# A change to a kernel

A Trainium2 kernel in Tile. Each change is traced through the code before it is run; then its result is given, and at the end why.

## The inputs

From the reference program:

~~~python
D_MODEL = 1024
BATCH = 1
SEQ = 256
DEPTH = 2
GRID_W = 64
CTX_LEN = 256
EPS = 1e-6
ROPE_BASE = 10000.0
ATTN_BLOCK = 128
A_HEADS = 4
A_DK = 128
A_DV = 128
A_WIDTH = A_HEADS * A_DK
HGRN_CHUNK = 16
B_HEADS = 4
B_HALF = 64
B_DV = 2 * B_HALF
B_WIDTH = B_HEADS * B_DV
EVEN_IN = 5 * A_WIDTH + 3 * B_WIDTH
C_HEADS = 16
C_KV_HEADS = 4
C_HEAD_DIM = 64
C_WINDOW = 128
ODD_IN = (C_HEADS + 2 * C_KV_HEADS) * C_HEAD_DIM
N_EXPERTS = 16
N_GROUPS = 4
EXPERTS_PER_GROUP = N_EXPERTS // N_GROUPS
TOP_K = 2
D_EXPERT = 1024
MOE_BLOCK = 128
N_EVEN = (DEPTH + 1) // 2
N_ODD = DEPTH // 2
F32 = jnp.float32
HEAD_DIM = 64
ATT_HEADS = D_MODEL // HEAD_DIM
ATT_WIDTH = ATT_HEADS * HEAD_DIM
ROT_DIM = HEAD_DIM // 4
ROPE_THETA = 500000.0
DILATED_PATTERNS = ((128, 1), (512, 4), (2048, 16))
MAX_REACH = 2048
Q_BLOCK = 128
SSM_WIDTH = D_MODEL // 2
SSM_GROUP = 16
SSM_GROUPS = SSM_WIDTH // SSM_GROUP
SSM_STATE = 64
POOL_WIDTH = 2 * D_MODEL
POOL_WINDOWS = (2, 4, 8, 16)
RMS_EPS = 1e-6
def setup_inputs(seed=0):
    out = dict(first_inputs(seed))
    for name, value in second_inputs(seed + 1).items():
        if name != "x":
            out[name + "_2"] = value
    return out
def setup_inputs(seed=0):
    import zlib
    import numpy as np
    out = dict(_drawn_inputs(seed))
    spreads = {}
    factors = {'hgrn_lb_logits': 8.0,
     'hgrn_onorm_g': 3.212,
     'swa_sink': 8.0,
     'ssm_a_re_2': 200.0,
     'ssm_glu_b_2': 8.0,
     'ssm_a_im_2': 33.768,
     'ssm_log_dt_2': 39.192,
     'ssm_b_re_2': 46.664,
     'ssm_b_im_2': 46.32,
     'ssm_c_re_2': 47.344,
     'ssm_c_im_2': 46.896}
    for name, (base, spread) in spreads.items():
        noise = np.random.default_rng([zlib.crc32(name.encode()), seed]).standard_normal(out[name].shape)
        drawn = base * np.exp(spread * noise) if base else spread * noise
        out[name] = __import__('jax').numpy.asarray(drawn.astype(out[name].dtype))
    for name, factor in factors.items():
        out[name] = (out[name] * factor).astype(out[name].dtype)
    return out
~~~

## The kernel

This version passes the check below. Parts that the changes do not touch are left out, as marked.

~~~python
import itertools
import math
from contextlib import ExitStack
import numpy as np
import concourse.bass as bass
import concourse.tile as tile
from concourse import mybir
from concourse._compat import with_exitstack
from concourse.bass import ds
F32 = mybir.dt.float32
F32R = mybir.dt.float32r
BF16 = mybir.dt.bfloat16
# ... lines 13 to 15 left out
OP = mybir.AluOpType
AX = mybir.AxisListType
P = 128
D = 1024
NE = 16
# ... lines 21 to 25 left out
def _consts():
# ... lines 27 to 50 left out
    cosb = np.ones((P, 256))
# ... lines 52 to 75 left out
class Kern:
    NW = 14
    NS = 3
    def __init__(self, ctx, tc, a, out, dbg=None):
        self.ctx, self.tc, self.nc, self.a, self.out, self.dbg = ctx, tc, tc.nc, a, out, dbg or {}
        nc = self.nc
        C = self.C = ctx.enter_context(tc.tile_pool(name="C", bufs=1))
        self.R = ctx.enter_context(tc.tile_pool(name="R", bufs=1))
# ... lines 84 to 91 left out
        self.K["ones"] = on
        self.ones = C.tile([P, P], F32, name="ones_f")
        nc.gpsimd.memset(self.ones, 1.0)
# ... lines 95 to 145 left out
    def wload(self, W, k0, kn, c0, cn):
        t = self.W.tile([P, 2048], F32, name="wch", tag="w")
        v = t[:, :kn * cn].rearrange("p (k c) -> p k c", k=kn)
        self.last_dma = self.nc.sync.dma_start(v, W.rearrange("(k p) c -> p k c", p=P)[:, k0:k0 + kn, c0:c0 + cn]).ins
        return v
    def split(self, v, perm=False):
# ... lines 152 to 162 left out
        else:
            self.last_h = nc.scalar.copy(h, v).ins
            self.last_l = e.tensor_tensor(l, v, h.bitcast(F32), op=OP.subtract).ins
# ... lines 166 to 179 left out
    def mm3(self, out, lh, ll, rh, rl, first, last, chk=False):
# ... lines 181 to 183 left out
        self.last_m = m(out, ll, rh, start=False, stop=last, skip_group_check=chk).ins
    def feat(self, outs, W, K, c0, x, xs, cn=512, perm=False, chk=False, it=None):
        for k, h, l in it or self.rows(W, K, c0, cn, perm):
            xh, xl = x(k)
            for i, o in enumerate(outs):
                cs = slice(i * P, (i + 1) * P)
                self.mm3(o, h[:, cs], l[:, cs], xh[:, xs], xl[:, xs], k == 0 and not (chk and i % 2), k == K - 1, chk)
    def tokm(self, outs, W, K, c0, x, ts, cn=512, chk=False):
        for k, h, l in self.rows(W, K, c0, cn):
            xh, xl = x(k)
            for i, (o, t) in enumerate(zip(outs, ts)):
                sl = slice(t * P, (t + 1) * P)
# ... lines 196 to 213 left out
    def rstd_rows(self, tiles, n, junk):
# ... lines 215 to 217 left out
        for i, x in enumerate(tiles):
            for h in range(2):
# ... lines 220 to 223 left out
                self.last_sq = nc.scalar.activation(j, src, AF.Square, accum_out=ss[:, i, h:h + 1]).ins
# ... lines 225 to 233 left out
    def row_squares(self, ss, tiles, after=None):
        for c in range(2):
            for t, x in enumerate(tiles):
                j = self.wk.tile([P, 512], F32, name="sq", tag="t2", bufs=self.t2b)
                with self.tc.issue_after(after) if after else ExitStack():
                    self.last_sq = self.nc.scalar.activation(j, x[:, c * 512:(c + 1) * 512], AF.Square, accum_out=ss[:, t, c:c + 1]).ins
# ... lines 240 to 281 left out
    def ada_group(self, layer, i, bank=False):
# ... lines 283 to 286 left out
        for k in range(8):
            w = self.wload(W, k, 1, i * 2048, 2048)
            if not bank:
                pm = ps.tile([P, 512], F32, name="pm", tag="tp", bufs=self.tpb)
            elif k == 0:
                pm = ps.tile([P, 512], F32, name="pm", tag="mm", bufs=2)
            for j in range(4):
                nc.tensor.matmul(pm[32 * j:32 * j + 32, :], self.scT[:, k, :], w[:, 0, j * 512:(j + 1) * 512],
                                 start=not bank or k == 0, stop=not bank or k == 7)
            if not bank or k == 7:
                nc.vector.tensor_tensor(M, M, pm, op=OP.add)
# ... lines 298 to 334 left out
    def ada_first(self, f):
        nc, wk, ps = self.nc, self.wk, self.ps
        W = self.a["ada_w"][0][:, :2048].rearrange("(k p) (v c) -> p k v c", p=P, v=2)
        pm = ps.tile([P, 512], F32, name="pm", tag="tp", bufs=self.tpb)
        for k in range(0, 8, 4):
# ... lines 340 to 342 left out
            for i in range(4):
                nc.tensor.matmul(pm[32 * i:32 * i + 32, :], self.scT[:, k + i, :], w[:, i].rearrange("p v c -> p (v c)"), start=k == 0, stop=k == 4)
        return pm
    def ada_first_T(self, pm, f):
        nc, wk, ps = self.nc, self.wk, self.ps
        M = wk.tile([P, 512], F32, name="M", tag="M", bufs=1)
        nc.vector.tensor_copy(M, pm)
# ... lines 350 to 356 left out
        cs = slice(2 * f, 2 * f + 2)
# ... lines 358 to 364 left out
    def norm_T(self, xs, A, B, hT, rstd, pool=False):
        dg = self.norm_rows(rstd, "dg", 1)
        for q in range(0, 8, 2):
            self.norm_evac(self.norm_turn(xs, dg, q, "tp", self.tpb), A, B, *(t[:, q:q + 2] for t in hT), q, pool)
    def norm_rows(self, rstd, tag, bufs):
        dg = self.wk.tile([P, 2, P], F32, name="dg", tag=tag, bufs=bufs)
        for i in range(2):
            self.last_dg = self.nc.vector.tensor_scalar(dg[:, i], self.ident, rstd[:, i:i + 1], None, op0=OP.mult).ins
# ... lines 373 to 379 left out
    def norm_evac(self, tp, A, B, hi, lo, q, pool):
        nc = self.nc
        t = self.wk.tile([P, 2, 256], F32, name="nt", tag="t2", bufs=self.t2b)
        for k in range(2):
            c = slice(q + k, q + k + 1)
            self.last_nt = nc.scalar.activation(t[:, k], tp[:, k].rearrange("p i c -> p (i c)"), AF.Identity, bias=B[:, c], scale=A[:, c]).ins
        nc.vector.tensor_copy(hi, t)
        e = nc.gpsimd if pool else nc.vector
        self.last_lo = e.tensor_tensor(lo, t, hi.bitcast(F32), op=OP.subtract).ins
# ... lines 389 to 393 left out
    def gain_T(self, xs, A, hT, banks, after=None):
        nc = self.nc
        for k in range(8):
# ... lines 397 to 402 left out
            with self.tc.issue_after(after) if after else ExitStack():
                self.last_nt = nc.scalar.mul(hi, src, A[:, k:k + 1]).ins
            self.last_lo = nc.vector.scalar_tensor_tensor(lo, src, A[:, k:k + 1], hi.bitcast(F32), op0=OP.mult, op1=OP.subtract).ins
    def along(self, r, tag, bufs):
# ... lines 407 to 411 left out
        nc.tensor.matmul(tp, self.ones, dg, start=True, stop=True)
# ... lines 413 to 415 left out
    def router_prep(self, layer, NT):
# ... lines 417 to 421 left out
        for r in range(nr):
# ... lines 423 to 434 left out
            nc.tensor.matmul(sp[:, r, :], self.ones, s1, start=True, stop=True)
# ... lines 436 to 438 left out
        self.NT = NT
    def router_half(self, c, lp, order):
        nc, ps, wk = self.nc, self.ps, self.wk
        cs = slice(c * 512, (c + 1) * 512)
# ... lines 443 to 445 left out
        for r in order:
            xt = wk.tile([P, 4, 256], F32, name="xrT", tag="g4", bufs=self.g4b)
            for i in range(2):
# ... lines 449 to 453 left out
                sq = nc.scalar.activation(j, X[:, cs], AF.Square, accum_out=self.rss[:, 2 * r + i, c:c + 1]).ins
                with self.tc.issue_after(sq):
                    self.last_xt = nc.scalar.copy(xt[:, :, i * P:(i + 1) * P], tp).ins
# ... lines 457 to 460 left out
    def x_gain(self):
        u = [self.W.tile([P, 2, D], F32, name="xg", tag="w") for _ in range(2)]
        self.XG = [u[t // 2][:, t % 2] for t in range(4)]
        for c in range(2):
            cs = slice(c * 512, (c + 1) * 512)
            for t in range(4):
                self.nc.gpsimd.tensor_tensor(self.XG[t][:, cs], self.X[t][:, cs], self.rows2[t // 2][:, 1, cs], op=OP.mult)
    def router_end(self, lp):
        nc, ps, wk, NT = self.nc, self.ps, self.wk, self.NT
# ... lines 470 to 476 left out
        self.rstd = self.C.tile([P, NT], F32, name="rstd", tag="rstd", bufs=1)
        nc.vector.tensor_copy(self.rstd, rs)
# ... lines 479 to 481 left out
        for r in range((NT + 1) // 2):
            l = self.lg[:, 2 * r:2 * r + 2]
            self.last_lg = nc.vector.tensor_tensor(l, l, self.SB[:, r:r + 1, :].to_broadcast([P, 2, NE]), op=OP.add).ins
        self.aff = self.C.tile([P, NT, NE], F32, name="aff", tag="aff", bufs=1)
        self.last_af = nc.scalar.activation(self.aff, self.lg, AF.Sigmoid).ins
    def layer0(self):
        nc, tc, a = self.nc, self.tc, self.a
        with ExitStack() as st:
# ... lines 490 to 511 left out
            all_ = slice(0, 512)
            self.ada_first_setup()
            for r in range(2):
                rstd = self.rstd_rows(xs[2 * r:2 * r + 2], D, [hk[1][r][:, 2 * (j // 2):2 * (j // 2) + 2, 256 * (j % 2):256 * (j % 2) + 256] for j in range(4)])
                for t in range(2):
                    nc.vector.tensor_scalar(xs[2 * r + t], xs[2 * r + t], rstd[:, t:t + 1], None, op0=OP.mult)
            def quarter(f):
                pm = self.ada_first(f)
# ... lines 520 to 527 left out
                self.ada_first_T(pm, f)
# ... lines 529 to 555 left out
            def tok_seg(c0, evac, tags="mu"):
                for f in range(2):
# ... lines 558 to 560 left out
                    for t in range(4):
                        evac(t, slice(f * 256, f * 256 + 256), o[t])
            Y = [self.R.tile([P, D], F32, name="Y", tag="big", bufs=5) for _ in range(4)]
            g = [Y[t][:, 512:] for t in range(4)]
            def ev_q(h, pm):
                s = wk.tile([P, 512], F32, name="sgq", tag="t2", bufs=self.t2b)
                nc.scalar.activation(s, pm, AF.Sigmoid)
                nc.vector.scalar_tensor_tensor(HU[h][:, 0], pm, 128 ** -0.5, s, op0=OP.mult, op1=OP.mult)
            def ev_g(t, cs, pm):
                s = wk.tile([P, 256], F32, name="sgg", tag="t2", bufs=self.t2b)
                nc.scalar.activation(s, pm, AF.Sigmoid)
                nc.vector.tensor_tensor(g[t][:, cs], pm, s, op=OP.mult)
            for h in range(4):
                ev_q(h, q0[h])
            with tc.issue_after(self.last_h), tc.issue_after(self.last_lo):
# ... lines 576 to 578 left out
            feat_seg(512, lambda h, pm: nc.scalar.activation(HU[h][:, 1], pm, AF.Sigmoid))
            v = v8(self.unit("vh"))
            tok_seg(1536, lambda t, cs, pm: nc.vector.tensor_copy(v[:, t, cs], pm))
            feat_seg(1024, lambda h, pm: nc.scalar.activation(HU[h][:, 2], pm, AF.Sigmoid))
            with tc.issue_after(self.last_h), tc.issue_after(self.last_l):
# ... lines 584 to 589 left out
            def rope_ev(dst):
                def f(h, pm):
                    nc.scalar.copy(dst[:, h], pm)
# ... lines 593 to 598 left out
            tok_seg(3584, lambda t, cs, pm: nc.scalar.copy(va[:, t, cs], pm))
# ... lines 600 to 603 left out
            for t in range(4):
                def evac(q, m, tp):
                    sl = slice(t * P, (t + 1) * P)
# ... lines 607 to 616 left out
            for c in range(2):
                cs = slice(c * 512, (c + 1) * 512)
                o = [ps.tile([P, 512], F32, name="mm", tag="mm" if c and t < 2 else "up", bufs=2 if c and t < 2 else 4) for t in range(4)]
                for k, h, l in self.rows(W2, 8, c * 512):
                    xh, xl = x(k)
                    for t in range(4):
                        ts = slice(t * P, (t + 1) * P)
# ... lines 624 to 682 left out
    def hgrn(self, HU, v, Y, S2):
# ... lines 684 to 692 left out
        for h in range(4):
            o_ps = None
            st = []
            for d in range(2):
# ... lines 697 to 704 left out
                rv = slice(None, None, -1 if d else 1)
# ... lines 706 to 758 left out
            for t in range(4):
                vt = v[:, t, h * P:(h + 1) * P]
                last = []
# ... lines 762 to 838 left out
    def route(self, NT, CB):
# ... lines 840 to 844 left out
        cmp=w.tile([P,NT*5,16],F32,name="cmp",tag="cmp",bufs=1)
        nc.gpsimd.memset(cmp,0.0)
        self_rb=self.rb.rearrange("p (g x) -> p g x",g=4)[:,None].to_broadcast([P,NT,4,4])
        with tc.issue_after(self.last_st):
            nc.vector.tensor_tensor(sel,aff.rearrange("p t (g x) -> p t g x",g=4),self_rb,op=OP.add)
        pr=w.tile([P,NT,4,6],F32,name="pr",tag="pr",bufs=1)
        nc.vector.tensor_tensor(pr[:,:,:,0:2],sel[:,:,:,0:2],sel[:,:,:,2:4],op=OP.add)
        nc.vector.tensor_tensor(pr[:,:,:,2:5],sel[:,:,:,0:3],sel[:,:,:,1:4],op=OP.add)
        nc.vector.tensor_tensor(pr[:,:,:,5:6],sel[:,:,:,0:1],sel[:,:,:,3:4],op=OP.add)
        nc.vector.tensor_reduce(sel5[:,:,4],pr,axis=AX.X,op=OP.max)
        s=sel5.rearrange("p t g x -> p (t g) x")
        for d in range(1,4):
            e=5*(3-d)+1
            nc.vector.tensor_tensor(cmp[:,:,d:d+e:5],s[:,:,:4-d],s[:,:,d:],op=OP.is_ge)
            nc.vector.tensor_tensor(cmp[:,:,4*d:4*d+e:5],s[:,:,d:],s[:,:,:4-d],op=OP.is_gt)
        wins=w.tile([P,NT,5,4],F32,name="wins",tag="wins",bufs=1)
        nc.vector.tensor_reduce(wins.rearrange("p t g x -> p (t g) x"),cmp.rearrange("p g (i j) -> p g i j",i=4),axis=AX.X,op=OP.add)
        gs=w.tile([P,NT,4],F32,name="gs",tag="gs",bufs=1)
        nc.vector.tensor_scalar(gs,wins[:,:,4],3.0,None,op0=OP.is_equal)
        oh=w.tile([P,2,NT,NE],F32,name="oh",tag="oh",bufs=1)
        for r in range(2):
            nc.vector.scalar_tensor_tensor(oh[:,r].rearrange("p t (g x) -> p t g x",g=4),wins[:,:,:4],3.0-r,gs[:,:,:,None].to_broadcast([P,NT,4,4]),
                                           op0=OP.is_equal,op1=OP.mult)
        gm=w.tile([P,NT],F32,name="gm",tag="gm",bufs=1)
        mk=w.tile([P,NT,NE],BF16,name="mk",tag="mk",bufs=1)
        nc.vector.tensor_tensor(mk,oh[:,0],oh[:,1],op=OP.add)
        tmp=w.tile([P,2,NT,NE],F32,name="tmpr",tag="tmpr",bufs=1)
        nc.vector.tensor_tensor(tmp,oh,aff[:,None].to_broadcast([P,2,NT,NE]),op=OP.mult)
        wts=w.tile([P,2,NT],F32,name="wts",tag="wts",bufs=1)
        pp=ps.tile([P,NT+1,NE],F32,name="pp",tag="tp",bufs=self.tpb)
        for t in range(NT):
            nc.tensor.matmul(pp[:,t,:],consts['tri'],mk[:,t,:],start=True,stop=(t==0))
            for u in range(t):
                nc.tensor.matmul(pp[:,t,:],consts['ones'],mk[:,u,:],start=False,stop=(u==t-1))
        for t in range(NT):
            nc.tensor.matmul(pp[:,NT,:],consts['ones'],mk[:,t,:],start=(t==0),stop=(t==NT-1))
        pos=w.tile([P,NT,NE],F32,name="pos",tag="pos",bufs=1)
        nc.vector.tensor_copy(pos,pp[:,:NT,:])
        cnt=w.tile([1,NE],I32,name="cnt",tag="cnt",bufs=1)
        nc.vector.tensor_copy(cnt,pp[:1,NT,:])
        mx=w.tile([1,1],F32,name="mx",tag="mx",bufs=1)
        nc.vector.tensor_reduce(mx,pp[:1,NT,:],axis=AX.X,op=OP.max)
        mxi=w.tile([1,1],I32,name="mxi",tag="mxi",bufs=1)
        nc.vector.tensor_copy(mxi,mx)
        pm=w.tile([P,NT,NE],F32,name="posm",tag="posm",bufs=1)
        nc.vector.scalar_tensor_tensor(pm,pos,1.0,mk,op0=OP.add,op1=OP.mult)
        nc.vector.tensor_scalar(pm,pm,-1.0,None,op0=OP.add)
        oh_=w.tile([P,NT,NE,CB],BF16,name="ohb",tag="ohb",bufs=1) if CB==64 else None
        ip=ps.tile([P,NE,5],F32,name="ip",tag="tp" if CB==128 else "U",bufs=self.tpb if CB==128 else 1)
        idx=w.tile([P,NE],I32,name="idx",tag="idx",bufs=1) if CB==128 else None
        tokf=w.tile([P,NE],F32,name="tokf",tag="tokf",bufs=1)
        wrow=w.tile([P,NE],F32,name="wrow",tag="wrow",bufs=1)
        mov=self.mov[:,:NT]
        def weights():
            nc.vector.tensor_reduce(wts,tmp,axis=AX.X,op=OP.add)
            nc.vector.tensor_tensor(gm,wts[:,0],wts[:,1],op=OP.add)
            nc.vector.reciprocal(gm,gm)
            nc.vector.tensor_tensor(wts,wts,gm[:,None].to_broadcast([P,2,NT]),op=OP.mult)
            we=w.tile([P,2,NT,NE],F32,name="we",tag="tmpr",bufs=1)
            nc.vector.tensor_tensor(we,oh,wts[:,:,:,None].to_broadcast([P,2,NT,NE]),op=OP.mult)
            v=we[:,0]
            nc.vector.tensor_tensor(v,v,we[:,1],op=OP.add)
            for i in range(3):
                nc.vector.tensor_copy(mov[:,:,:,2+i],v)
                if i<2:
                    nc.vector.tensor_tensor(v,v,mov[:,:,:,2+i],op=OP.subtract)
        def onehot(e):
            oc=[]
            for t in range(NT):
                o=oh_[:,t,e] if CB==64 else w.tile([P,P],BF16,name="ohs",tag="ohs",bufs=12)
                nc.vector.tensor_scalar(o,consts['iota'][:,:CB],pm[:,t,e:e+1],None,op0=OP.is_equal)
                oc.append(o)
            return oc
        def select(e,oc,cols):
            for t in range(NT):
                for p in range(0,P,CB):
                    nc.tensor.matmul(ip[p:p+CB,e,cols],oc[t],mov[:,t,e,cols],start=(t==0),stop=(t==NT-1))
        def tokens(es):
            nc.vector.tensor_reduce(tokf[:,es],ip[:,es,0:2],axis=AX.X,op=OP.add)
            if idx is not None:
# ... lines 925 to 931 stand in the diff
        R=dict(idx=idx,wts=wts,cnt=cnt,mxi=mxi,tokf=tokf,wrow=wrow,oh=oh_)
        def rest():
            weights()
            if CB==64:
                select(0,ones[0],slice(2,5))
                for e in ((1,4),(4,8),(8,16)):
                    others(*e)
            else:
                others(0,4)
            tm2=w.tile([P,2,NT,NE],F32,name="tmpq",tag="tmpr",bufs=1)
            nc.vector.tensor_tensor(tm2,oh,pos[:,None].to_broadcast([P,2,NT,NE]),op=OP.mult)
            pl=w.tile([P,2,NT],F32,name="pl",tag="pl",bufs=1)
            nc.vector.tensor_reduce(pl,tm2,axis=AX.X,op=OP.add)
            nc.vector.tensor_tensor(tm2,oh,consts['eid'][:,None,None,:].to_broadcast([P,2,NT,NE]),op=OP.mult)
            ex=w.tile([P,2,NT],F32,name="ex",tag="ex",bufs=1)
            nc.vector.tensor_reduce(ex,tm2,axis=AX.X,op=OP.add)
            inn=w.tile([P,2,NT],F32,name="inn",tag="inn",bufs=1)
            nc.vector.tensor_scalar(inn,pl,float(CB),None,op0=OP.is_lt)
            R.update(ex=ex,pl=pl,inn=inn)
        if CB==64:
            ones={0:onehot(0)}
            select(0,ones[0],slice(0,2))
            tokens(slice(0,1))
            ones[1]=onehot(1)
# ... lines 956 to 962 stand in the diff
        nc.vector.scalar_tensor_tensor(ng,ex,float(NE-self.NS),inn,op0=OP.is_lt,op1=OP.mult)
        ds_=w.tile([P,2,NT],F32,name="dsf",tag="dsf",bufs=1)
        nc.vector.scalar_tensor_tensor(ds_,ex,float(CB),pl,op0=OP.mult,op1=OP.add)
        zr=float((NE-self.NS)*CB)
        nc.vector.scalar_tensor_tensor(ds_,ds_,-zr,ng,op0=OP.add,op1=OP.mult)
        dest=w.tile([P,2,NT],I32,name="dest",tag="dest",bufs=1)
        nc.vector.tensor_scalar(dest,ds_,zr,None,op0=OP.add)
        R.update(dest=dest,others=others)
        return R
    def ffn(self, layer, NT, CB, rs, after, side=None):
        nc, tc, a = self.nc, self.tc, self.a
        wg, wu, wd = a["moe_w_gate"][layer], a["moe_w_up"][layer], a["moe_w_down"][layer]
        with ExitStack() as st:
            self.ps = ps = st.enter_context(tc.tile_pool(name="psM%d" % layer, bufs=1, space=bass.MemoryType.PSUM, reuse_waits="tile"))
            self.wk = wk = st.enter_context(tc.tile_pool(name="wkM%d" % layer, bufs=1, reuse_waits="tile"))
            big = CB == 128
            self.tpb = 2 if big else 1
            self.t2b = 2
            self.ygb = 4
            h2d = tc.dram_tile([NT * P, D], F32, name="h2d%d" % layer)
            xs = self.X[:NT]
            if big:
                yd = tc.dram_tile([(NE - self.NS) * CB + 1, D], F32, name="yd%d" % layer)
                self.xu = [self.unit("xu%d" % i, F32R).rearrange("p (b k c) -> p b k c", b=2, k=8) for i in range(2)]
# ... lines 987 to 1003 stand in the diff
                self.last_st = self.last_lg
                self.gs2 = (self.GT[layer, 0], self.ST[layer, 0])
                self.rb3 = wk.tile([P, NT, 3, P], BF16, name="rb3", bufs=1)
                rp = wk.tile([P, NT], BF16, name="rp", bufs=1)
                rr = wk.tile([P, NT], F32, name="rr", bufs=1)
                for i in range(3):
                    v = rr if i else self.rstd
                    for t in range(NT):
                        with tc.issue_after(self.last_af):
                            if i + t == 0:
                                tc.keep_in_program_order(nc.scalar.preload_act_table_set("silu_and_others"))
                            nc.scalar.mul(self.rb3[:, t, i], self.ones, v[:, t:t + 1])
                    if i < 2:
                        nc.gpsimd.tensor_copy(rp, v)
                        self.last_p = nc.gpsimd.tensor_tensor(rr, v, rp, op=OP.subtract).ins
            if big:
                tc.keep_in_program_order(nc.scalar.preload_act_table_set("silu_and_others"))
            R = self.route(NT, CB)
            g2 = {}
            def gates2():
                u = self.W.tile([P, 2, D], F32, name="g2", tag="w")
                for i, r in enumerate(sorted(set(rs))):
                    nc.sync.dma_start(u[:, i], self.md[layer][r, 3:4, :].to_broadcast([P, D]))
                    g2[r] = u[:, i]
            if not big:
                self.g2 = wk.tile([P, 512], F32, name="g2", bufs=1)
                for c in range(2):
                    with tc.issue_after(self.last_p):
                        nc.gpsimd.dma_start(self.g2[64 * c:64 * c + 64], self.md[layer][0, 3:4, c * 512:(c + 1) * 512].to_broadcast([64, 512]))
            def add(t, y):
                f = y[0]
                nc.gpsimd.tensor_tensor(f, f, y[1], op=OP.add)
                nc.gpsimd.tensor_tensor(f, f, g2[rs[t]], op=OP.mult)
                nc.gpsimd.tensor_tensor(xs[t], xs[t], f, op=OP.add)
            def add1(t, f):
                if big:
                    g = g2[rs[t]]
                else:
                    g = self.ou[0][:, D:]
                    if t == 0:
                        nc.sync.dma_start(g, self.md[layer][0, 3:4, :].to_broadcast([P, D]))
                nc.gpsimd.tensor_tensor(f, f, g, op=OP.mult)
                nc.vector.tensor_tensor(xs[t], xs[t], f, op=OP.add)
            def add_ps(t, c, o, n):
                cs = slice(c * 512, (c + 1) * 512)
                if big:
                    if n % 2 == 0:
                        self.fs = wk.tile([P, 2, 512], F32, name="fs", tag="s", bufs=1)
                    f = self.fs[:, n % 2]
                    nc.vector.tensor_tensor(f, o, g2[rs[t]][:, cs], op=OP.mult)
                    (nc.gpsimd if n % 2 else nc.vector).tensor_tensor(xs[t][:, cs], xs[t][:, cs], f, op=OP.add)
                    self.squares(t, c)
                else:
                    nc.vector.tensor_tensor(xs[t][:, cs], xs[t][:, cs], o, op=OP.add)
            if not big:
                nc.gpsimd.tensor_tensor(self.fpg, self.fpg, self.preg[:, 0], op=OP.mult)
            if big:
                self.nss = self.C.tile([P, 4, 2], F32, name="nss", tag="rss", bufs=1)
            over = lambda: self.overflow(NT, CB, wg, wu, wd, h2d, R, self.K, add1)
            if big:
                self.run_moe(NT, wg, wu, wd, h2d, yd, R, gates2, add, add_ps, over, after)
            else:
                self.run_small(NT, wg, wu, wd, R, add_ps, over, after, side)
# ... lines 1067 to 1079 stand in the diff
        x = (self.xu[0][:, 0], self.xu[0][:, 1])
        for q in range(0, 8, 4):
            self.split_evac(x[0][:, q:q + 4], x[1][:, q:q + 4], o[:, q:q + 4])
        return x
    def gather(self, CB, h2d, idx, e, slot=0):
        nc, w, ps, ident = self.nc, self.wk, self.ps, self.ident
        if CB == 128:
            u = self.xu[slot % 2]
            xh, xl = u[:, 0], u[:, 1]
            xg = w.tile([P, D], F32, name="xg", tag="xg", bufs=1)
            nc.gpsimd.indirect_dma_start(out=xg[:], out_offset=None, in_=h2d[:, :], in_offset=bass.IndirectOffsetOnAxis(ap=idx[:, e:e + 1], axis=0))
            for q in range(2):
                tp = ps.tile([P, 4, P], F32, name="tp", tag="tp", bufs=self.tpb)
                for c in range(4):
                    nc.tensor.transpose(tp[:, c, :], xg[:, (q * 4 + c) * P:(q * 4 + c + 1) * P], ident)
                self.split_evac(xh[:, q * 4:q * 4 + 4, :], xl[:, q * 4:q * 4 + 4, :], tp)
            return (xh, xl)
        xT = w.tile([P, 8, CB], F32, name="xT", tag="xT", bufs=2)
        xg = w.tile([P, 512], F32, name="xg", tag="s", bufs=2)
        nc.gpsimd.indirect_dma_start(out=xg[:], out_offset=None, in_=h2d.rearrange("t (h c) -> (t h) c", h=2), in_offset=bass.IndirectOffsetOnAxis(ap=idx[:, e:e + 1], axis=0))
        tp = ps.tile([P, 4, P], F32, name="tp", tag="tp", bufs=self.tpb)
        for c in range(4):
            nc.tensor.transpose(tp[:, c, :], xg[:, c * P:(c + 1) * P], ident)
        nc.vector.tensor_copy(xT.rearrange("p (h c) s -> p c h s", h=2), tp.rearrange("p c (h s) -> p c h s", h=2))
        return xT
    def mm(self, CB, out, x, load, mid=None):
        nc = self.nc
        for k0 in range(0, 8, 2):
            v = load(k0)
            if CB == 64 and not isinstance(v, list):
                v = [v[:, i] for i in range(2)]
            if mid and k0 == 4:
                mid()
            for k in range(k0, k0 + 2):
                if CB == 128:
                    h, l = self.split(v[:, k - k0:k - k0 + 1])
                    for f in range(2):
                        cs = slice(f * 512, (f + 1) * 512)
                        self.mm3(out[:, f], x[0][:, k], x[1][:, k], h[:, 0, cs], l[:, 0, cs], k == 0, k == 7)
                else:
                    for f in range(2):
                        self.last_m = nc.tensor.matmul(out[f * 64:f * 64 + 64, :], x[:, k, :], v[k - k0][:, f * 512:(f + 1) * 512],
                                                       start=(k == 0), stop=(k == 7)).ins
    def gate(self, CB, xT, lg, mid=None):
        nc, w, ps = self.nc, self.wk, self.ps
        shp = [P, 2, 512] if CB == 128 else [P, 512]
        G = ps.tile(shp, F32, name="G", tag="G", bufs=1)
        self.mm(CB, G, xT, lg, mid)
        s = w.tile(shp, F32, name="s", tag="s", bufs=1 if CB == 128 else 2)
        if CB == 128:
            for h in range(2):
                nc.scalar.activation(s[:, h], G[:, h], AF.Silu)
        else:
            self.last_s = nc.scalar.activation(s, G, AF.Silu).ins
        return s
    def up(self, CB, s, xT, lu):
        nc, ps = self.nc, self.ps
        U = ps.tile([P, 2, 512] if CB == 128 else [P, 512], F32, name="U", tag="U", bufs=1)
        self.mm(CB, U, xT, lu)
        if CB == 128:
            for h in range(2):
                nc.vector.tensor_tensor(s[:, h], s[:, h], U[:, h], op=OP.mult)
        else:
            self.last_v = nc.vector.tensor_tensor(s, s, U, op=OP.mult).ins
    def gu(self, CB, xT, lg, lu):
        s = self.gate(CB, xT, lg)
        self.up(CB, s, xT, lu)
        return s
    def hidden_T(self, CB, s):
        nc, w, ps, ident = self.nc, self.wk, self.ps, self.ident
        if CB == 128:
            hT = (self.hu[:, 0], self.hu[:, 1])
            for q in range(2):
                tp = ps.tile([P, 4, P], F32, name="tp", tag="tp", bufs=self.tpb)
                for c in range(4):
                    nc.tensor.transpose(tp[:, c, :], s[:, q, c * P:(c + 1) * P], ident)
                self.split_evac(hT[0][:, q * 4:q * 4 + 4, :], hT[1][:, q * 4:q * 4 + 4, :], tp)
        else:
            hT = w.tile([P, 8, CB], F32, name="hTe", tag="hTe", bufs=1)
            tp = ps.tile([P, 4, P], F32, name="tp", tag="tp", bufs=self.tpb)
# ... lines 1160 to 1163 left out
    def down(self, CB, s, ld, store, wr=None, hT=None):
# ... lines 1165 to 1172 left out
        if wr is not None:
            nc.vector.tensor_scalar(y[:, 0], Y[:, 0], wr, None, op0=OP.mult)
            nc.scalar.mul(y[:, 1], Y[:, 1], wr)
# ... lines 1176 to 1181 left out
    def run_moe(self, NT, wg, wu, wd, h2d, yd, R, gates2, add, add_ps, over, after):
        nc, tc, w, ps, CB = self.nc, self.tc, self.wk, self.ps, P
# ... lines 1184 to 1187 left out
        def onehot(i):
            for t in range(NT):
                f = w.tile([P, 1], F32, name="tokt", tag="tokt", bufs=2)
                nc.vector.tensor_scalar(f, R["tokf"][:, n0 + i:n0 + i + 1], -float(P * t), None, op0=OP.add)
                nc.vector.tensor_scalar(ohT[0][:, i * NT + t], self.K["iota"], f, None, op0=OP.is_equal)
        def parts(i, c, Y):
            wr = R["wrow"][:, n0 + i:n0 + i + 1]
            nc.scalar.mul(ys[i][:, c], Y[:, c], wr)
            nc.vector.scalar_tensor_tensor(ys[i][:, 2 + c], Y[:, c], wr, ys[i][:, c].bitcast(F32), op0=OP.mult, op1=OP.subtract)
        def sums(c, first, last):
            for i in range(0, NT, 2):
# ... lines 1199 to 1201 left out
                for q in range(first, last):
# ... lines 1203 to 1206 left out
                if last == self.NS:
# ... lines 1208 to 1210 left out
        xT = R["x0"]
# ... lines 1212 to 1215 left out
        for e in range(NE - 1):
            xn = self.gather(CB, h2d, R["idx"], e + 1, e + 1)
            self.up(CB, s, xT, ld(wu[e]))
            if 4 + 3 * e < NE:
                with tc.issue_after(self.last_l), tc.issue_after(self.last_m):
# ... lines 1221 to 1230 left out
            else:
# ... lines 1232 to 1240 left out
                onehot(e - n0)
# ... lines 1242 to 1246 left out
        onehot(self.NS - 1)
# ... lines 1248 to 1253 left out
        for c in range(2):
            cs = slice(c * 512, (c + 1) * 512)
# ... lines 1256 to 1265 left out
    def run_small(self, NT, wg, wu, wd, R, add_ps, over, after, side=None):
        nc, w, ps, CB = self.nc, self.wk, self.ps, 64
        ld = lambda W: (lambda k: self.pre.pop(0) if self.pre else self.wload(W, k, 2, 0, D))
        acc = [[ps.tile([P, 512], F32, name="acc", tag="acc", bufs=2 * NT) for _ in range(2)] for _ in range(NT)]
        def rows(e):
# ... lines 1271 to 1283 left out
            gain, shift = (v[:, :, None].to_broadcast([P, 8, CB]) for v in self.gs2)
            nc.vector.tensor_tensor(xT, tp, rc[:, None, :].to_broadcast([P, 8, CB]), op=OP.mult)
            nc.vector.tensor_tensor(xT, xT, gain, op=OP.mult)
            self.last_v = nc.vector.tensor_tensor(xT, xT, shift, op=OP.add).ins
            return xT
        def sums(e, Y):
# ... lines 1290 to 1299 left out
            def f():
                for c in range(2):
                    for t in range(NT):
                        r = slice(64 * c, 64 * c + 64)
# ... lines 1304 to 1316 left out
        with self.tc.issue_after(first):
# ... lines 1318 to 1352 left out
    def side_step(self, side):
        with self.tc.issue_after(self.last_v), self.tc.issue_after(self.last_p):
            return next(side, True) is None
    def overflow(self, NT, CB, wg, wu, wd, h2d, R, consts, add):
        nc,w,tc=self.nc,self.wk,self.tc
        CO=NT*P-CB; nb=CO//CB
        with ExitStack() as late:
            for i in self.late:
                late.enter_context(tc.issue_after(i))
            mreg=nc.values_load(R['mxi'][:1,0:1],min_val=0,max_val=NT*P)
        with tc.If(mreg>CB):
# ... lines 1364 to 1368 left out
            if CB==64:
                for t in range(NT):
# ... lines 1371 to 1373 left out
                    nc.vector.tensor_scalar(h,h,self.rstd[:,t:t+1],None,op0=OP.mult)
# ... lines 1375 to 1450 left out
    def x_parts(self, c):
        nc = self.nc
        cs = slice(c * 512, (c + 1) * 512)
# ... lines 1454 to 1460 left out
    def layer1(self):
        nc, tc, a = self.nc, self.tc, self.a
        with ExitStack() as st:
# ... lines 1464 to 1469 left out
            rstd = self.rstd_of(self.nss, 4)
            for r in (1, 0):
                self.norm_T(self.X[2 * r:2 * r + 2], self.AT[1, r], self.BT[1, r], hT[r], rstd[:, 2 * r:2 * r + 2])
# ... lines 1473 to 1484 left out
            behind = tc.issue_after(self.last_dg)
            behind.__enter__()
            for k, h, l in self.rows(W, 8, 1024):
                f, e = k == 0, k == 7
                for r in (1, 0):
                    xh, xl = hT[r][0][:, k], hT[r][1][:, k]
                    for i in range(2):
                        cs = slice(i * P, (i + 1) * P)
                        self.mm3(up[i][:, 256 * r:256 * r + 256], h[:, cs], l[:, cs], xh, xl, f and r == 1, e, True)
                    for t in range(2):
                        ts = slice(t * P, (t + 1) * P)
# ... lines 1496 to 1503 left out
            def queries(s):
                b = [ps.tile([P, 2, 256], F32, name="qb", tag="mm", bufs=2) for _ in range(2)]
                self.feat([b[i // 2][:, i % 2] for i in range(4)], W, 8, s * 512, lambda k: (hT[0][0][:, k], hT[0][1][:, k]),
                          slice(0, 256), perm=True, chk=True)
# ... lines 1508 to 1513 left out
            def attend(s, t, beside={}):
# ... lines 1515 to 1554 left out
                sl = slice(t * P, (t + 1) * P)
# ... lines 1556 to 1558 left out
            def out_weights(c, q):
                cs = slice(c * 512, (c + 1) * 512)
# ... lines 1561 to 1565 left out
            def out_half(c, q, ws=None):
                if q == 0:
                    o[:] = [ps.tile([P, 512], F32, name="mm", tag="up", bufs=4) for _ in range(2)]
                for k0, (h, l) in zip(range(0, 4, 2), ws or out_weights(c, q)):
                    for k in range(2):
                        j = 4 * q + k0 + k
                        for t in range(2):
                            ts = slice(t * P, (t + 1) * P)
# ... lines 1574 to 1582 left out
            for c in range(2):
                cs = slice(c * 512, (c + 1) * 512)
                if c:
                    out_half(c, 0)
                    lp = ps.tile([P, 512], F32, name="lp", tag="mm", bufs=2)
                    with tc.issue_after(self.last_h):
# ... lines 1589 to 1600 left out
            with tc.issue_after(self.last_xt):
# ... lines 1602 to 1659 left out
    def ssm_prep(self):
# ... lines 1661 to 1723 left out
        for c in range(2):
            nc.gpsimd.memset(Bx[c], 0.0)
            for g in range(2):
                pp = slice(64 * g, 64 * g + 64)
# ... lines 1728 to 1739 left out
        for c, nm in enumerate(("ssm_c_re_2", "ssm_c_im_2")):
# ... lines 1741 to 1748 left out
            if c == 0:
                nc.scalar.copy(self.LC[0][:, 0], tp)
                nc.scalar.mul(self.LC[0][:, 1], tp, -1.0)
            else:
                nc.scalar.mul(self.LC[1][:, 0], tp, -1.0)
# ... lines 1754 to 1760 left out
        for k in range(8):
            n = 2 ** k
            for q in range(4):
                i0 = 16 * k + 4 * q
                C = c1[:, i0:i0 + 4, None].to_broadcast([P, 4, n])
# ... lines 1766 to 1778 left out
    def post(self, o, g, out=None):
        nc, wk = self.nc, self.wk
        for t in range(2):
            ss = self.C.tile([P, 4, 2], F32, name="ss", tag="ss", bufs=2)[:, :1]
            ys = []
            for c in range(2):
                j = wk.tile([P, 512], F32, name="sq", tag="t2", bufs=self.t2b)
                self.last_sq = nc.scalar.activation(j, o[2 * t + c], AF.Square, accum_out=ss[:, 0, c:c + 1]).ins
# ... lines 1787 to 1790 left out
            for c in range(2):
                cs = slice(c * 512, (c + 1) * 512)
# ... lines 1793 to 1796 left out
    def out_proj(self, o, W, k0, n, K, m, first, last):
        for i0 in range(k0, k0 + n, 2):
            w = self.wload(W, i0, 2, 0, D)
            hl = [self.split(w[:, i:i + 1]) for i in range(2)]
            end = last and i0 + 2 == k0 + n
            for k, t in [(k, t) for t in range(2) for k in range(2)] if end else [(k, t) for k in range(2) for t in range(2)]:
                h, l = hl[k]
                mh, ml = m(i0 + k)
                ts = slice(t * P, (t + 1) * P)
                for c in range(2):
                    cs = slice(c * 512, (c + 1) * 512)
                    self.mm3(o[2 * t + c], mh[:, ts], ml[:, ts], h[:, 0, cs], l[:, 0, cs], first and i0 + k == k0, end and k == 1)
    def proj2(self, x, W, K, c0, tag, bufs, it=None):
        b = [self.ps.tile([P, 2, 256], F32, name="pj", tag=tag, bufs=bufs) for _ in range(2)]
        self.feat([b[i // 2][:, i % 2] for i in range(4)], W, K, c0, x, slice(0, 256), chk=True, it=it)
# ... lines 1812 to 1822 left out
    def even2(self):
        nc, tc, a = self.nc, self.tc, self.a
        with ExitStack() as st:
# ... lines 1826 to 1840 left out
            for c in range(2):
                cs = slice(c * 512, (c + 1) * 512)
                for t in range(2):
                    j = wk.tile([P, 512], F32, name="sqg", tag="t2", bufs=self.t2b)
                    with tc.issue_after(self.last_lo):
                        nc.vector.tensor_tensor(j, xs[t][:, cs], self.gains[:, 0, cs], op=OP.mult)
                    with tc.issue_after(self.last_sq):
# ... lines 1848 to 1857 left out
            with tc.issue_after(self.last_l):
# ... lines 1859 to 1879 left out
            for s in range(2):
# ... lines 1881 to 1888 left out
                for t in range(2):
                    nc.scalar.mul(v[:, t, s * 512:(s + 1) * 512], o[t], rf[:, 2 + t:3 + t])
# ... lines 1891 to 1900 left out
    def dil_pair(self, j, qT, kT, v, ga, dil, ma):
# ... lines 1902 to 1904 left out
        for t in range(2):
            o, n = cols[t]
            for m in range(2):
                r = slice(64 * m, 64 * m + 64)
# ... lines 1909 to 1948 left out
    def ssm(self, uT, gs, mh):
# ... lines 1950 to 1958 left out
        for q in range(4):
            yp = ps.tile([P, 256], F32, name="yps", tag="yp", bufs=1)
            zs = []
            for j in range(4):
                i = 4 * q + j
                r = slice(32 * j, 32 * j + 32)
# ... lines 1965 to 1983 left out
            for n, (lc, k, c) in enumerate(((0, 0, 0), (1, 1, 1), (2, 1, 0), (2, 0, 1))):
                for j in range(4):
                    r = slice(32 * j, 32 * j + 32)
# ... lines 1987 to 1990 left out
        for c in range(4):
            pm = ps.tile([P, 256], F32, name="gl", tag="bu", bufs=2)
            for k in range(4):
                nc.tensor.matmul(pm, gw[:, k, c * P:(c + 1) * P], yT[:, k], start=(k == 0), stop=(k == 3))
            s = wk.tile([P, 256], F32, name="sy", tag="rot", bufs=2)
            nc.scalar.activation(s, pm, AF.Sigmoid, bias=gb[:, c:c + 1])
# ... lines 1997 to 1999 left out
    def odd2(self):
        nc, tc, a = self.nc, self.tc, self.a
        with ExitStack() as st:
# ... lines 2003 to 2011 left out
            with tc.issue_after(self.last_sq):
# ... lines 2013 to 2107 left out
~~~

## The check

Each version is built for the chip and then run in the instruction-level simulator with its race detector on. The run must end, and the outputs must be finite and agree with the reference within bounds. A version can fail by a data race, a semaphore race, a deadlock, NaN or inf, wrong values, a read of memory that it has not written, or a refusal by the build. The simulator fills memory that was never written with NaN and refuses most reads of bytes that still belong to an earlier tile. Tile gives a tile its slot at its first write; tiles of one tag take their slots in the order in which the code first writes them, while other ready work may be reordered; a deadlock over slots is found when the kernel is built.

## Change 1, to the kernel above

~~~diff
--- before.py
+++ after.py
@@ -925,7 +925,8 @@
                 nc.vector.tensor_copy(idx[:,es],tokf[:,es])
         def others(e0,e1):
             for e in range(e0,e1):
-                select(e,ones.get(e) or onehot(e),slice(0,5))
+                if CB==64 or e!=1:
+                    select(e,ones.get(e) or onehot(e),slice(0,5))
             tokens(slice(e0,e1))
             es=slice(0 if e0==1 else e0,e1)
             nc.vector.tensor_reduce(wrow[:,es],ip[:,es,2:5],axis=AX.X,op=OP.add)
@@ -956,7 +957,11 @@
             R['rest']=rest
             return R
         ones={}
-        R['x0']=self.first_x(NT,pm)
+        def second():
+            ones[1]=onehot(1)
+            select(1,ones[1],slice(0,5))
+            tokens(slice(1,2))
+        R['x0']=self.first_x(NT,pm,second)
         rest()
         ex,pl,inn=R['ex'],R['pl'],R['inn']
         ng=w.tile([P,2,NT],F32,name="ng",tag="ng",bufs=1)
@@ -987,17 +992,13 @@
                 self.hu = wk.tile([P, 2, 8, P], F32R, name="hu", bufs=1)
             if big:
                 shift = lambda t: self.rows2[t // 2][:, 0]
+                self.last_st = self.last_lg
                 for t in range(NT):
                     h = self.XG[t]
-                    if t == 0:
-                        with tc.issue_after(self.last_lg):
-                            self.last_st = nc.vector.scalar_tensor_tensor(h, h, self.rstd[:, :1], shift(0), op0=OP.mult, op1=OP.add).ins
-                    else:
-                        with tc.issue_after(self.last_af) if t > 1 else ExitStack():
-                            last = nc.scalar.mul(h, h, self.rstd[:, t:t + 1]).ins
+                    with tc.issue_after(self.last_af) if t > 1 else ExitStack():
+                        last = nc.scalar.mul(h, h, self.rstd[:, t:t + 1]).ins
                 for t in range(NT):
-                    if t:
-                        nc.gpsimd.tensor_tensor(self.XG[t], self.XG[t], shift(t), op=OP.add)
+                    nc.gpsimd.tensor_tensor(self.XG[t], self.XG[t], shift(t), op=OP.add)
                     with tc.issue_after(last):
                         nc.scalar.dma_start(h2d[t * P:(t + 1) * P, :], self.XG[t])
             else:
@@ -1067,13 +1068,15 @@
     def preload(self, layer, n):
         W = [self.a["moe_w_" + s][layer][0] for s in ("gate", "up")]
         self.pre = [self.wload(W[i // 4], 2 * (i % 4), 2, 0, D) for i in range(n)]
-    def first_x(self, NT, pm):
+    def first_x(self, NT, pm, second):
         nc = self.nc
         oc = [self.hu[:, 0, t] for t in range(NT)]
         for t in range(NT):
             nc.vector.tensor_scalar(oc[t], self.K["iota"], pm[:, t, :1], None, op0=OP.is_equal)
         o = self.ps.tile([P, 8, P], F32, name="x0", tag="U", bufs=1)
         for t in range(NT):
+            if t == 2:
+                second()
             for c in range(8):
                 nc.tensor.matmul(o[:, c], self.XG[t][:, c * P:(c + 1) * P], oc[t].bitcast(F32), start=t == 0 and c % 4 == 0,
                                  stop=t == NT - 1, skip_group_check=True)
~~~

### Trace

1. The diff, in order.
- `others`: for CB 128, expert 1 is skipped in the loop; this touches PSUM tile `ip`, columns of expert 1.
- `route` tail: adds `second()`, which writes onehot tiles (tag "ohs"), `ip[:,1,0:5]`, `tokf[:,1]` and `idx[:,1]`; it is passed to `first_x`.
- `ffn`: `last_st` becomes `last_lg`; `XG[0]` now goes through ScalarE `mul` and GpSimd add, as tiles 1 to 3 do.
- `first_x`: calls `second()` at t == 2, between matmuls into `o` (tag "U").

2. The `ffn` rewrite. Does `XG[0]` still hold x·gain·rstd + shift? `nc.scalar.mul(h, h, self.rstd[:, t:t + 1])` for t = 0..3, then `nc.gpsimd.tensor_tensor(self.XG[t], self.XG[t], shift(t), op=OP.add)` for t = 0..3. For t = 0 that is the same multiply and add in two roundings. All operands are SBUF tiles, so GpSimd is legal. Each h2d DMA follows its own add, and Tile tracks that dependence. The values agree.

3. Is `last_st` bound where `route` uses `tc.issue_after(self.last_st)`? `last_lg` is set in `router_end` by a VectorE instruction, and the guarded `sel` add is also VectorE. The same assignment already stands in the small branch. The edge points backward, so it forms no cycle.

4. Pool tags around `second()`. In the big case tpb = 2: `pp` and `ip` both carry tag "tp". `pp` is first written by the count matmuls, and `ip` is now first written inside `first_x`. No other "tp" tile is first written between them in the printed lines. `o` is [P,8,P] fp32 = 4096 bytes, two banks of tag "U", separate from `ip`. No slot wait can close a cycle here.

5. The onehot tiles. `onehot(1)` allocates four "ohs" tiles of twelve, and their only readers are the four matmuls of `select(1,...)`. Later `others(0,4)` builds experts 0, 2 and 3, twelve more tiles. Recycling needs only the expert 1 matmuls to finish, and these precede them in PE order. This place closes.

6. PSUM bits. `o` starts with `start=t == 0 and c % 4 == 0`, so banks 0 and 1 are cleared once each at c = 0 and c = 4. After t = 0 and t = 1 the group is open. `second()` then starts a group with `start=(t==0)` in `ip`. The Trainium skill's PSUM page says the clear covers the whole 2 KiB bank in the written quadrants; `ip` is [P,16,5] fp32 = 320 bytes in its own bank. The sums in `o` survive. Within `ip`, expert 1 is complete at t = 3 before expert 0 starts; a later start clears bits but not the data of expert 1. This closes as well.

7. Does each column that `select` reads exist by then? `second()` runs `select(1,ones[1],slice(0,5))`. Its matmul is `nc.tensor.matmul(ip[p:p+CB,e,cols],oc[t],mov[:,t,e,cols],...)`, so it reads `mov[:,t,1,0:5]` for t = 0, 1, 2, 3. Columns 0 and 1 are token numbers: `tokens` sums `ip[:,es,0:2]`. Columns 2, 3 and 4 are the three bf16 parts of the routing weight, summed into `wrow`. Their printed writer is `nc.vector.tensor_copy(mov[:,:,:,2+i],v)` for i = 0, 1, 2, inside `weights()`.

8. Where does `weights()` run? Only in `rest()`. The new order is `R['x0']=self.first_x(NT,pm,second)` and then `rest()`. So the program order is: `first_x` t = 0, 1; the four matmuls reading `mov[:,0..3,1,0:5]`; `first_x` t = 2, 3; then `weights()` writes columns 2 to 4. Tile orders accesses as traced, so the later write becomes a write after read and cannot supply the earlier read. No race results: the read is ordered before the write.

9. Does an earlier route call fill the columns? The big ffn produces `nss`, which `layer1` reads in `rstd_of(self.nss, 4)`, so the big case belongs to layer 0, the first mixture. No earlier `weights()` exists. The setup of `self.mov` is in left-out lines; the printed code needs only columns 0 and 1 from it, since 2 to 4 were always written by `weights()` first.

10. Is expert 1 repaired later? `rest()` calls `others(0,4)`; at e = 1 the condition `CB==64 or e!=1` is 128 ≠ 64 and 1 = 1, so it is skipped. `tokens(slice(0,4))` rereads good token columns. `nc.vector.tensor_reduce(wrow[:,es],ip[:,es,2:5],...)` with es = 0:4 then takes `ip[:,1,2:5]`, made from the premature columns. `wrow` for expert 1 scales its `down` output, so the bad values would reach layer 0's result.

11. The other part of `second()`: `tokens(slice(1,2))` reduces `ip[:,1,0:2]` and copies to int32 `idx[:,1]`. PSUM columns are independent, so the token indices are sound. The CB 64 branch returns before this code and keeps all its selections.

12. Weighing. Steps 2 to 6 close. Steps 7 to 10 give a read of `mov[:,t,1,2:5]` ahead of its only printed writer, on every schedule. The memory there was never written on the printed lines, so the simulator holds NaN in it, and the first event is that matmul read. If hidden setup had filled the columns with numbers, the weight of expert 1 would be wrong. The forecast is a failure by reading unwritten memory.

Verdict before the run: it reads memory that it has not written, or goes out of bounds (chance of passing: 3 in 100).

### Result

The version read memory that it had not written, or went out of bounds.

~~~text
RuntimeError: Attempt to read data for sbuf tensor mov_561 (id: 96) accessed memory that's partially uninitialized
~~~

## Trying a fix

Steps 7 and 8 found this: `mov_561` is `self.mov`, and its uninitialized part is columns 2 to 4, which `select(1,ones[1],slice(0,5))` reads before `weights()`. The early selection must take columns 0 and 1 only; `others(0,4)` must select the weight columns afterwards.

~~~diff
--- before.py
+++ after.py
@@ -926,6 +926,5 @@
         def others(e0,e1):
             for e in range(e0,e1):
-                if CB==64 or e!=1:
-                    select(e,ones.get(e) or onehot(e),slice(0,5))
+                select(e,ones.get(e) or onehot(e),slice(2 if CB==128 and e==1 else 0,5))
             tokens(slice(e0,e1))
             es=slice(0 if e0==1 else e0,e1)
@@ -960,5 +959,5 @@
         def second():
             ones[1]=onehot(1)
-            select(1,ones[1],slice(0,5))
+            select(1,ones[1],slice(0,2))
             tokens(slice(1,2))
         R['x0']=self.first_x(NT,pm,second)
~~~

The early matmuls now read only token columns, and columns 2 to 4 are read after `weights()`. The four tiles of `ones[1]` live longer: with experts 0 and 2 they fill all twelve "ohs" slots, but expert 1 is selected before expert 3 reuses them. The second start in `ip` clears bits, not the finished token sums. The left-out setup of columns 0 and 1 is the remaining risk, and a small one. Chance of passing: 88 in 100.

The patched version passed the check.

The run confirms the cure: the weight columns are now read after `weights()`, and the outputs agree with the reference within the check's bounds; the patched version was not run on a chip. The patch keeps the early token selection and gives up only the early weight selection. `tokens(slice(0,4))` still rewrites `idx[:,1]`, so the gather of expert 1 still waits for it; the token sums in `ip` are unchanged, so the same indices are written again.

## Why change 1 failed

The deciding rule, that unwritten SBUF may as a rule not be read, comes from the check. Before the change, expert 1 was selected inside `others(0,4)`, after `weights()`. A chip would be harmed too (not run): the code sums the leftover bytes into `wrow` for expert 1, and since `others` skips that expert nothing recomputes it.

The trace in hindsight. Steps 7, 8 and 10 decided it, and they hold. The recount agrees: 16·5·4 = 320 bytes for `ip`, 8·128·4 = 4096 bytes for `o`, and twelve one-hot tiles for experts 0, 2 and 3. Step 9 left the setup of `self.mov` open because its lines are left out; the message settles that it did not fill the whole region read. The trace named no second fault, and the run of the patched version showed none. The rewritten `XG[0]` path and `last_st = self.last_lg` of steps 2 and 3 also stand in the patched version.

To carry over. When a read is moved ahead of code that fills part of its operand, check the writer of every part that it reads: here two columns were ready early and three were written only later by `weights()`.
